# A change to a kernel

A Trainium2 kernel in raw Bass. Each change is traced through the code before it is run; then its result is given, and at the end why.

## The inputs

From the reference program:

~~~python
D_MODEL = 1024
BATCH = 1
SEQ = 1024
DEPTH = 1
DEC_BATCH = 1
DEC_SEQ = 64
PAST_LEN = 512
CHUNK = 64
HEAD_DIM = 64
A_HEADS = 8
A_KV = 2
IDX_HEADS = 4
IDX_DIM = 64
TOPK_MAX = 256
Q_BLOCK = 128
B_HEADS = 8
B_KV = 2
WINDOW = 128
W_CHUNKS = WINDOW // CHUNK
A_WIDTH = A_HEADS * HEAD_DIM
B_WIDTH = B_HEADS * HEAD_DIM
N_BUCKETS = 32
MAX_DISTANCE = 1024
EPS = 1e-6
NEG = -1e30
COL_NAMES = ('a_q', 'a_k', 'a_v', 'a_z', 'i_q', 'i_k', 'i_w', 'b_q', 'b_k', 'b_v', 'b_z', 'g_a', 'g_b')
COL_SIZES = (A_WIDTH, A_KV * HEAD_DIM, A_KV * HEAD_DIM, A_WIDTH, IDX_HEADS * IDX_DIM, IDX_DIM, IDX_HEADS,
             B_WIDTH, B_KV * HEAD_DIM, B_KV * HEAD_DIM, B_WIDTH, D_MODEL, D_MODEL)
IN_WIDTH = sum(COL_SIZES)
kernel_name = 'hybrid_dsa_swa_stream_step'
_drawn_inputs = setup_inputs
def setup_inputs(seed: int = 0) -> dict:
    key = jax.random.key(seed)
    ks = jax.random.split(key, 22)
    f32 = jnp.float32
    def nrm(k, shape, s=1.0):
        return s * jax.random.normal(k, shape, f32)
    wc = min(WINDOW, PAST_LEN)
    return {
        'x_prompt': nrm(ks[0], (BATCH, SEQ, D_MODEL)),
        'x_sample': nrm(ks[1], (DEC_BATCH, DEC_SEQ, D_MODEL)),
        'cache_a_k': nrm(ks[2], (DEPTH, DEC_BATCH, PAST_LEN, A_KV, HEAD_DIM)),
        'cache_a_v': nrm(ks[3], (DEPTH, DEC_BATCH, PAST_LEN, A_KV, HEAD_DIM)),
        'cache_a_ik': nrm(ks[4], (DEPTH, DEC_BATCH, PAST_LEN, IDX_DIM)),
        'cache_b_k': nrm(ks[5], (DEPTH, DEC_BATCH, wc, B_KV, HEAD_DIM)),
        'cache_b_v': nrm(ks[6], (DEPTH, DEC_BATCH, wc, B_KV, HEAD_DIM)),
        'c_prompt': nrm(ks[7], (BATCH, D_MODEL)),
        'c_sample': nrm(ks[8], (DEC_BATCH, D_MODEL)),
        'norm_g': 1.0 + nrm(ks[9], (DEPTH, D_MODEL), 0.05),
        'w_ada': nrm(ks[10], (DEPTH, D_MODEL, 3 * D_MODEL), 0.5 * D_MODEL ** -0.5),
        'b_ada': nrm(ks[11], (DEPTH, 3 * D_MODEL), 0.01),
        'w_in': nrm(ks[12], (DEPTH, D_MODEL, IN_WIDTH), D_MODEL ** -0.5),
        'a_q_norm': 1.0 + nrm(ks[13], (DEPTH, HEAD_DIM), 0.05),
        'a_k_norm': 1.0 + nrm(ks[14], (DEPTH, HEAD_DIM), 0.05),
        'b_q_norm': 1.0 + nrm(ks[15], (DEPTH, HEAD_DIM), 0.05),
        'b_k_norm': 1.0 + nrm(ks[16], (DEPTH, HEAD_DIM), 0.05),
        'b_sinks': nrm(ks[17], (DEPTH, B_HEADS)),
        'rel_bias': nrm(ks[18], (N_BUCKETS, A_HEADS + B_HEADS), 0.5),
        'w_oa': nrm(ks[19], (DEPTH, A_WIDTH, D_MODEL), A_WIDTH ** -0.5),
        'w_ob': nrm(ks[20], (DEPTH, B_WIDTH, D_MODEL), B_WIDTH ** -0.5),
        'w_out': nrm(ks[21], (DEPTH, D_MODEL, D_MODEL), D_MODEL ** -0.5),
    }
def setup_inputs(seed=0):
    import zlib
    import numpy as np
    out = dict(_drawn_inputs(seed))
    spreads = {}
    factors = {'cache_a_k': 5.068,
     'cache_a_v': 3.998,
     'cache_a_ik': 4.492,
     'b_ada': 4.099,
     'a_q_norm': 8.0,
     'b_q_norm': 43.38,
     'b_sinks': 64.0,
     'rel_bias': 6.302}
    for name, (base, spread) in spreads.items():
        noise = np.random.default_rng([zlib.crc32(name.encode()), seed]).standard_normal(out[name].shape)
        drawn = base * np.exp(spread * noise) if base else spread * noise
        out[name] = jnp.asarray(drawn.astype(out[name].dtype))
    for name, factor in factors.items():
        out[name] = (out[name] * factor).astype(out[name].dtype)
    return out
~~~

## The kernel

This version passes the check below. Parts that the changes do not touch are left out, as marked.

~~~python
import concourse.bass as bass
from concourse import mybir
from contextlib import ExitStack
F32 = mybir.dt.float32
F32R = mybir.dt.float32r
BF16 = mybir.dt.bfloat16
I32 = mybir.dt.int32
ALU = mybir.AluOpType
ACT = mybir.ActivationFunctionType
AX = mybir.AxisListType
D = 1024
KD = D // 128
SEQ, DEC, PAST, WIN = 1024, 64, 512, 128
TOK = SEQ + DEC
NT = SEQ // 128 + 1
SAMPLE = NT - 1
HD = 64
# ... lines 18 to 25 left out
BIAS_L = 1151
EPS = 1e-6
SBUF0 = 16512
def rows_of(t):
    return DEC if t == SAMPLE else 128
# ... lines 31 to 34 left out
def build_program(nc, t):
    ctx = ExitStack()
    with ctx:
        def at(name, shape, dt, offset):
            return nc.alloc_sbuf_tensor_at(name, shape, dt, offset=SBUF0 + offset)
        def sem(name):
            return ctx.enter_context(nc.semaphore(name))
        PS = ctx.enter_context(nc.psum_tensor("PS", [128, 8, 512], F32))
        def bank(b):
            return PS[:, b, :]
# ... lines 45 to 53 left out
        IKT = at("IKT", [128, 2, SEQ], F32R, XB + 17408)
        IKTS = at("IKTS", [128, 2, PAST + DEC], F32R, XB + 25600)
        STG2 = at("STG2", [128, 2, CW], F32, XB + 30208)
        STG = at("STG", [128, 3, CW], F32, XB)
# ... lines 58 to 60 left out
        SCB = XB + 34816
# ... lines 62 to 123 left out
        KTAS = at("KTAS", [128, 2, 2, PAST + DEC], F32R, 57344)
        QKV = at("QKV", [128, 2, NAT_W], F32, WB)
        QS = at("QS", [128, 16, 2, HD], F32R, WB + 12288)
        KS = at("KS", [128, 4, 4, HD], F32R, WB + 20480)
# ... lines 128 to 131 left out
        KTBS = at("KTBS", [128, 2, 2, WIN + DEC], F32R, 118784)
# ... lines 133 to 142 left out
        PT = [at("PT0", [128, 1024], F32, SCB + 8192), at("PT1", [128, 1024], F32, SCB + 12288),
              at("PT2", [128, 1024], F32, XB + 18432)]
        KSC = at("KSC", [128, 2, 4, HD], F32R, SCB + 16384)
        ATS = at("ATS", [128, 2, 4, 128], F32, off[0])
# ... lines 147 to 173 left out
        btad = nc.dram_tensor("btad", [128, 8, 1024], F32).ap()
        btbd = nc.dram_tensor("btbd", [128, 8, 256], F32).ap()
# ... lines 176 to 200 left out
        gate_sb = sem("gate_sb")
# ... lines 202 to 236 left out
        zt_in = [sem(f"zt_in{i}") for i in range(2)]
# ... lines 238 to 252 left out
        tev_act = sem("tev_act")
        pv_pe = sem("pv_pe")
# ... lines 255 to 260 left out
        att_done = sem("att_done")
# ... lines 262 to 316 left out
        STG_Q = [p - NT for p in range(NP)]
# ... lines 318 to 328 left out
        UNITS = [(tt, br, h) for tt in range(NT) for br in range(2) for h in HEADS]
        NU = len(UNITS)
        OPROJ = [(0, 0), (0, 1), (1, 0), (1, 1), (0, 2), (1, 2)] + [(j, g) for j in range(2, KD) for g in range(3)]
        def unit_keys(u):
            tt, br, _ = UNITS[u]
            return keys_b(tt) if br else keys_of(tt)
        def paired(u):
            return unit_keys(u) <= 256
        PSLOT = []
        for u in range(NU):
            PSLOT.append(PSLOT[-1] if paired(u) and u % 2 else len(set(PSLOT)))
        def p_col(u, b):
            return 128 * (b + (u % 2) * ((unit_keys(u) + 127) // 128) * paired(u))
        def slot_free(u):
            return (max([v for v in range(u) if PSLOT[v] == PSLOT[u] - 3]) // 2 + 1) if PSLOT[u] >= 3 else 0
        S0, S1 = -23, NU + 9
        TP = {s: [] for s in range(S0, S1)}
        for s in range(S0, S1):
            if 0 <= s - 3 < NU and not paired(s - 3):
                for j in range((unit_keys(s - 3) + 511) // 512):
                    TP[s].append(("P", s - 3, j))
            if 0 <= s - 4 < NU and paired(s - 4) and s % 2 == 0:
                TP[s].append(("P", s - 4, 0))
        for tt in range(NT):
            base = 16 * (tt - 1)
            for j in range(4):
                TP[base + 9 + j].append(("Q", tt, j))
            for j in range(2):
                TP[base + 13 + j].append(("K", tt, j))
        for i in range(5):
            TP[16 * (2 + i) + 6].append(("C", i, 0))
        for g in range(2 * NT):
            TP[8 * g + 10].append(("R", g, 0))
        TQ = [(s, x) for s in range(S0, S1) for x in TP[s]]
        TIDX = {x: q for q, (_, x) in enumerate(TQ)}
        EARLY_T = 4
        assert all(TQ[n][1] == ("Q", 0, n) for n in range(EARLY_T))
        PREP0 = {16 * (tt - 1): tt for tt in range(NT)}
# ... lines 367 to 373 stand in the diff
        def k_stores(tt):
            return tt + 1 + (tt >= SAMPLE - 1) + (tt >= SAMPLE)
        EV = []
        for q, (_, x) in enumerate(TQ):
            if x[0] == "P" and unit_keys(x[1]) > 512:
                EV.append("SV"[x[2]])
            else:
                EV.append("V" if EV.count("V") <= EV.count("S") else "S")
        def evacs(q):
            return EV[:q + 1].count("V"), EV[:q + 1].count("S")
        def wait_evacs(eng, q):
            v, a = evacs(q)
            if v:
                eng.wait_ge(tev_dve, v)
            if a:
                eng.wait_ge(tev_act, a)
        def wait_evac(eng, q):
            eng.wait_ge(tev_dve if EV[q] == "V" else tev_act, evacs(q)[EV[q] == "S"])
        def last_t(u):
            return TIDX[("P", u - u % 2 * paired(u), (unit_keys(u) + 511) // 512 - 1)]
# ... lines 394 to 400 stand in the diff
                full, part = min(4, nk // 128), nk % 128 if nk < 512 else 0
                dst = PT[PSLOT[u] % 3][:, 512 * j:512 * (j + 1)].rearrange("p (b n) -> p b n", b=4)
                if slot_free(u):
                    eng.wait_ge(pv_pe, slot_free(u))
                if paired(u):
                    nb = full + (part > 0)
                    src = src[:, 0:2 * nb, :].rearrange("p (u b) n -> p u b n", u=2)
                    dst = dst[:, 0:2 * nb, :].rearrange("p (u b) n -> p u b n", u=2)
                    last = copy(dst[:, :, 0:full, 0:r], src[:, :, 0:full, 0:r])
                    if part:
                        last = copy(dst[0:part, :, full, 0:r], src[0:part, :, full, 0:r])
                else:
                    if full:
                        last = copy(dst[:, 0:full, 0:r], src[:, 0:full, 0:r])
                    if part:
                        last = copy(dst[0:part, full, 0:r], src[0:part, full, 0:r])
            elif x[0] == "Q":
                if x[1] == 1:
                    eng.wait_ge(min_done, 8)
                if x[1] >= 2:
                    eng.wait_ge(qk_pe, 16 * (x[1] - 1))
                r = rows_of(x[1])
                last = copy(QT[x[1] % 2][:, 4 * x[2]:4 * x[2] + 4, 0:r], src[:, :, 0:r])
            elif x[0] == "R":
                g, r = x[1], rows_of(x[1] // 2)
                if g >= 2:
                    eng.wait_ge(rdd_out[g % 2], 16 * (g // 2))
                last = copy(RDT[:, g % 2, 0:r], src[0:8, 0, 0:r])
            else:
                if x[0] == "C":
                    dst = KTAS[:, :, :, 128 * x[1]:128 * (x[1] + 1)] if x[1] < 4 else KTBS[:, :, :, 0:WIN]
                elif x[1] == SAMPLE:
                    dst = KTBS[:, :, :, WIN:WIN + DEC] if x[2] else KTAS[:, :, :, PAST:PAST + DEC]
# ... lines 434 to 440 stand in the diff
            link(nc.vector.tensor_scalar(i, v.bitcast(I32), 1, None, ALU.arith_shift_right))
            link(nc.vector.tensor_scalar(i, i, -1.0, float(0x5F3759DF), ALU.mult, ALU.add))
            for step in range(3):
                y = out if step else i.bitcast(F32)
                link(nc.vector.tensor_tensor(tmp, y, y, ALU.mult))
                link(nc.vector.tensor_tensor(tmp, tmp, v, ALU.mult))
                link(nc.vector.tensor_scalar(tmp, tmp, -0.5, 1.5, ALU.mult, ALU.add))
                link(nc.vector.tensor_tensor(out, y, tmp, ALU.mult))
        def token_scale(eng, k, a, b):
            for m0, m1, j in ((a, min(b, SEQ), 0), (SEQ, b, 1)):
                if m0 < m1:
                    x = XT[:, k, m0:m1]
                    if eng is nc.vector:
                        last = nc.vector.tensor_scalar(x, x, SCL[:, k, j:j + 1], MOD[:, k, j:j + 1], ALU.mult, ALU.add)
                    else:
                        last = nc.scalar.activation(x, x, ACT.Identity, scale=SCL[:, k, j:j + 1], bias=MOD[:, k, j:j + 1])
            return last
        w_all_v = t["w_all"].rearrange("(k p) n -> p k n", p=128)
        N_SMALL, N_LATE = 3, 4
        block = ctx.enter_context(nc.Block())
        @block.sync
        def _(sp):
# ... lines 463 to 485 left out
            def xn_load(tt):
                src = t["x_sample"] if tt == SAMPLE else t["x_prompt"][tcols(tt), :]
                sp.dma_start(XNAT[tt][0:rows_of(tt), :], src).then_inc(x_in[tt], 16)
# ... lines 489 to 491 left out
            for dst, src in ((IDF[:], t["ident"]), (NG[:], t["ng_cols"]), (BADA[:], t["bada_cols"])):
                sp.dma_start(dst, src).then_inc(consts_in, 16)
            for tt in range(4, NT):
                xn_load(tt)
            for k in range(KD):
                wada_load(0, k)
                if k == 2:
                    for dst, src in ((RELB[:], t["rel_bias"]), (ONEH[:], t["onehot"]), (GAM[:], t["gammas"]), (SINK[:], t["sinks"])):
                        sp.dma_start(dst, src).then_inc(late_in, 16)
# ... lines 501 to 513 left out
            for i in range(ITEMS):
                if i < NT:
                    r = rows_of(i)
                    sp.wait_ge(idx_evac, i + 1)
                    dst = t["sa_ik"] if i == SAMPLE else t["pa_ik"][tcols(i), :]
                    sp.dma_start(dst, NIDX[0:r, i % 2, 256:320]).then_inc(ik_out[i % 2], 16)
# ... lines 520 to 528 left out
            for p, (c, j, w) in enumerate(PIECES):
# ... lines 530 to 551 left out
                if p == ZP[GK]:
                    sp.wait_ge(gate_sb, 1)
                    for b in range(4):
                        sp.dma_start(gated[:, 256 * b:256 * (b + 1)], GSB[32 * b:32 * b + 2, :]).then_inc(gated_out, 16)
                if c == NCH - 1 and j == 0:
# ... lines 557 to 563 left out
                    for dst, src in ((t["pa_v"], snat[0:SEQ, 640:768]), (t["sa_v"], snat[SEQ:TOK, 640:768]),
# ... lines 565 to 568 left out
                        sp.dma_start(dst, src).then_inc(copy_out, 16)
# ... lines 570 to 584 left out
            for dst, src in ((CK[:, 0:4, :], t["cache_ak"].rearrange("(n p) c -> p n c", p=128)), (CK[:, 4, :], t["cache_bk"]),
# ... lines 586 to 588 left out
                sp.dma_start(dst, src).then_inc(rest_in, 16)
# ... lines 590 to 608 left out
                for b in range(2):
                    sp.dma_start(GT[:, (i + 2) % 3, b, 0:gn], gz[D * (1 + b) + 128 * j:D * (1 + b) + 128 * (j + 1), g0:g0 + gn]).then_inc(g_in[i % 3], 16)
            def early_loads():
                sp.wait_ge(qs_lo, NT)
                sp.wait_ge(tr_pe, TIDX[("K", SAMPLE, 1)] + 1)
                sp.wait_ge(k_out, 16 * k_stores(SAMPLE))
                sp.wait_ge(xn4_ready, NT)
                z_load(0)
                z_load(1)
                for j in range(2):
                    o_load(j)
            for s in range(S0, S1):
                if s == NU - 14:
                    early_loads()
                if s == NU + 1:
                    sp.wait_ge(exp_done, NU)
                    g_load(0)
                if s == 13:
                    sp.dma_start(BTA[:, :, 0:768], btad[:, :, 0:768]).then_inc(bta_in, 16)
                tt = prep(s, LOAD_AT)
# ... lines 629 to 636 stand in the diff
                    sp.dma_start(ATS[:, g % 2, :, 0:r],
                                 gz[512 * (g % 2):512 * (g % 2) + 512, tcols(g // 2)].rearrange("(b p) n -> p b n", p=128)).then_inc(zt_in[g % 2], 16)
                if s in RB_AT:
                    g = RB_AT[s]
                    r = rows_of(g // 2)
                    wait_evac(sp, TIDX[("R", g, 0)])
                    sp.dma_start(rdd[g, :, 0:r], RDT[:, g % 2, 0:r]).then_inc(rdd_out[g % 2], 16)
                if s - 1 in RB_AT:
                    g = RB_AT[s - 1]
                    r = rows_of(g // 2)
                    sp.wait_ge(rdd_out[g % 2], 16 * (g // 2 + 1))
                    if g >= 1:
                        sp.wait_ge(zr_done, g)
                    for kv in range(2):
                        sp.dma_start(RB[HD * kv:HD * (kv + 1), :, 0:r],
                                     bass.AP(rdd.tensor, 1024 * g + 512 * kv, [[0, HD], [128, 4], [1, r]])).then_inc(rb_in, 16)
                tt = prep(s, SPLIT_AT)
                if tt is not None:
                    r = rows_of(tt)
                    if tt >= 1:
                        sp.wait_ge(xn4_ready, tt + 1)
                        dst = t["sa_k"] if tt == SAMPLE else t["pa_k"][tcols(tt), :]
                        sp.dma_start(dst, XNB[0:r, 8:10, :]).then_inc(k_out, 16)
# ... lines 660 to 663 left out
                if s in OUT_AT:
                    g = OUT_AT[s]
                    tt, br = g // 2, g % 2
                    sp.wait_ge(zr_done, g + 1)
                    sp.dma_start(attd[512 * br:512 * (br + 1), tcols(tt)].rearrange("(b p) n -> p b n", p=128),
                                 ATS[:, g % 2, :, 0:rows_of(tt)]).then_inc(att_out[g % 2], 16)
# ... lines 670 to 692 left out
            def x_load(i):
# ... lines 694 to 698 left out
                src = t["x_sample"] if tt == SAMPLE else t["x_prompt"][tcols(tt), :]
                sp.dma_start(XR[0:rows_of(tt), i % 3, :], src[:, YW * c:YW * (c + 1)]).then_inc(xr_in[i % 3], 16)
# ... lines 701 to 704 left out
            for i in range(NYC * NT):
# ... lines 706 to 710 left out
                dst = t["y_sample"] if tt == SAMPLE else t["y_prompt"][tcols(tt), :]
                sp.dma_start(dst[:, YW * c:YW * (c + 1)], YO[0:rows_of(tt), i % 3, :]).then_inc(y_out[i % 3], 16)
# ... lines 713 to 723 left out
        def _(pool):
# ... lines 725 to 756 left out
            for p, (c, j, w) in enumerate(PIECES):
                if c == 1:
                    continue
                if w[0] == "z":
# ... lines 761 to 765 left out
                    nc.gpsimd.tensor_tensor(STG[:, q % 3, 0:gn], ZS[:, z % 2, 0:gn], ZC[:, z % 2, 0:gn], ALU.mult).then_inc(z_pool, 1)
# ... lines 767 to 774 left out
            for s in range(S0, S1):
                tt = prep(s, NORM_AT)
                if tt is not None:
# ... lines 778 to 780 left out
                    for g, (c0, h0, n) in enumerate(((0, 0, 8), (512, 8, 2), (768, 10, 8), (1280, 18, 2))):
                        last = nc.gpsimd.tensor_tensor(
                            XG[0:r, h0:h0 + n, :], q[:, c0:c0 + 64 * n].rearrange("p (h d) -> p h d", h=n),
                            GAM[0:r, g:g + 1, :].broadcast_to([r, n, HD]), ALU.mult)
# ... lines 785 to 789 left out
                    nc.gpsimd.tensor_tensor(XNB[0:r, :, :], XG[0:r, :, :],
                                            RYQ[0:r, 20 * tt:20 * tt + 20].unsqueeze(2).broadcast_to([r, 20, HD]), ALU.mult).then_inc(xn4_ready, 1)
                tt = prep(s, SPLIT_AT)
                if tt is not None:
                    r = rows_of(tt)
                    if tt >= 1:
                        pool.wait_ge(tr_pe, TIDX[("K", tt - 1, 1)] + 1)
                    for br in range(2):
                        ry = RYQ[0:r, 20 * tt + 10 * br:20 * tt + 10 * br + 10]
                        nc.gpsimd.tensor_tensor(QS[0:r, 8 * br:8 * br + 8, 0, :], XG[0:r, 10 * br:10 * br + 8, :],
                                                ry[:, 0:8].unsqueeze(2).broadcast_to([r, 8, HD]), ALU.mult)
                        for d in range(2):
                            last = nc.gpsimd.tensor_tensor(KS[0:r, 2 * br:2 * br + 2, d, :], XG[0:r, 10 * br + 8:10 * br + 10, :],
                                                           ry[:, 8:10].unsqueeze(2).broadcast_to([r, 2, HD]), ALU.mult)
                    last.then_inc(qs_hi, 1)
                    pool.wait_ge(qs_hi, tt + 1)
                    for br in range(2):
                        nc.gpsimd.tensor_tensor(QS[0:r, 8 * br:8 * br + 8, 1, :], XNB[0:r, 10 * br:10 * br + 8, :],
                                                QS[0:r, 8 * br:8 * br + 8, 0, :].bitcast(F32), ALU.subtract)
                    for b in range(2):
                        for br in range(2):
                            last = nc.gpsimd.tensor_tensor(KS[0:r, 2 * br:2 * br + 2, 2 + b, :], XNB[0:r, 10 * br + 8:10 * br + 10, :],
                                                           KS[0:r, 2 * br:2 * br + 2, 0, :].bitcast(F32), ALU.subtract)
                    last.then_inc(qs_lo, 1)
                if s == NU + 2:
                    wo_low(0)
                if s in ZR_AT:
                    g = ZR_AT[s]
                    r = rows_of(g // 2)
                    pool.wait_ge(att_done, g + 1)
                    pool.wait_ge(rb_in, 32 * (g + 1))
                    z = ATS[:, g % 2, :, 0:r]
                    nc.gpsimd.tensor_tensor(z, z, RB[:, :, 0:r], ALU.mult).then_inc(zr_done, 1)
                if s in CACHE_STEP:
                    i = CACHE_STEP[s]
                    pool.wait_ge(cache_hi, i + 1)
                    for b in range(2):
                        last = nc.gpsimd.tensor_tensor(KSC[:, :, 2 + b, :], CK[:, i, :].rearrange("p (h d) -> p h d", h=2),
                                                       KSC[:, :, 0, :].bitcast(F32), ALU.subtract)
                    last.then_inc(cache_lo, 1)
            wo_low(1)
            for i in range(3 * KD):
                j, g = OPROJ[i]
                g0, gn = GROUPS[g]
                pool.wait_ge(m_hi, i + 1)
                nc.gpsimd.tensor_tensor(ML[:, j, g0:g0 + gn], TM[:, i % 2, 2, 0:gn], MH[:, j, g0:g0 + gn].bitcast(F32), ALU.subtract).then_inc(m_lo, 1)
                if g == 2 and j + 2 < KD:
                    pool.wait_ge(ow_hi, j + 3)
                    nc.gpsimd.tensor_tensor(WOL[j % 2][:], ORAW[:, j % 2, :, :], WOH[j % 2][:].bitcast(F32), ALU.subtract).then_inc(ow_lo, 1)
                if g == 1 and 2 <= j < 6:
                    q = j - 2
                    pool.wait_ge(u_hi, 2 * (q + 1))
                    nc.gpsimd.tensor_tensor(UL[0][:, 2 * q:2 * q + 2, :], UQ[q % 2][:], UH[0][:, 2 * q:2 * q + 2, :].bitcast(F32), ALU.subtract).then_inc(u_lo, 2)
# ... lines 843 to 854 left out
        def _(act):
# ... lines 856 to 877 left out
            for q in range(2 * NT):
                tt, half = q // 2, q % 2
                r = rows_of(tt)
                act.wait_ge(xt_pe, q + 1)
                nc.scalar.activation(XT[:, 4 * half:4 * half + 4, tcols(tt)],
                                     bank(q % 2).rearrange("p (k n) -> p k n", k=4)[:, :, 0:r], ACT.Copy).then_inc(xt_evac, 1)
            def idx_out(i):
# ... lines 885 to 889 left out
                nc.scalar.activation(NIDX[0:r, i % 2, :], bank(ibank(i))[0:r, 0:IDX_W], ACT.Copy).then_inc(idx_evac, 1)
# ... lines 891 to 912 left out
            def relus(tt):
                for h in range(4):
# ... lines 915 to 917 left out
                    v = PS[0:r, 4 + 2 * (n % 2):6 + 2 * (n % 2), :].rearrange("p b n -> p (b n)")[:, 0:nk]
                    nc.scalar.activation(v, v, ACT.Relu, scale=HD ** -0.5 * 0.5).then_inc(relu_done, 1)
            def nat_evac(c, j, p):
                r = rows_of(j)
                dst = STG2[0:r, p % 2, :] if c == 1 else STG[0:r, STG_Q[p] % 3, :]
                if c == 1 and p >= 2:
                    act.wait_ge(stg2_out[p % 2], 16 * (p // 2))
                nc.scalar.activation(dst, bank(pbank(p))[0:r, :], ACT.Copy).then_inc(nat_copied, 1)
                act.wait_ge(nat_copied, p + 1)
                blocks = [b for b in range(8) if (8 * (c - 1) + b) % 12 < 10]
                for b in blocks:
                    f = 8 * (c - 1) + b
                    head = 10 * (f // 12) + f % 12
                    v = bank(pbank(p))[0:r, HD * b:HD * (b + 1)]
                    last = nc.scalar.activation(v, v, ACT.Square, accum_out=SSQ[0:r, 20 * j + head:20 * j + head + 1])
                last.then_inc(piece_ev, 1)
            for i in range(ITEMS + 1):
# ... lines 935 to 947 left out
                if i >= 1:
# ... lines 949 to 953 left out
                    if j < NT:
                        nc.scalar.activation(IQT[:, :, tcols(j)], bank(2).rearrange("p (h n) -> p h n", h=4)[:, :, 0:r], ACT.Copy)
                    if j < SAMPLE:
                        dst = IKT[:, :, tcols(j)]
                    elif j == SAMPLE:
                        dst = IKTS[:, :, PAST:PAST + DEC]
                    else:
                        dst = IKTS[:, :, 128 * (j - NT):128 * (j - NT + 1)]
                    nc.scalar.activation(dst, bank(3)[:, 0:256].rearrange("p (h n) -> p h n", h=2)[:, :, 0:r], ACT.Copy).then_inc(idx_tev, 1)
# ... lines 963 to 965 left out
            def bias_table(j):
                if j < 4:
                    cols, dst, first = slice(256 * j, 256 * j + 256), btad, 127 + 256 * j
                else:
                    cols, dst, first = slice(0, 256), btbd, 8 * BIAS_L + 895
                act.wait_ge(bvd_out, 16)
                nc.scalar.dma_start(dst[:, :, cols].rearrange("p h j -> h p j"),
                                    bass.AP(bvd.tensor, first, [[BIAS_L, 8], [-1, 128], [1, 256]])).then_inc(bias_out, 16)
            for p, (c, j, w) in enumerate(PIECES):
# ... lines 975 to 982 left out
                else:
                    gn = GROUPS[w[2]][1]
                    if w[0] == "g":
                        nc.scalar.activation(STG[:, q % 3, 0:gn], bank(pbank(p))[:, 0:gn], ACT.Sigmoid).then_inc(piece_ev, 1)
                    else:
# ... lines 988 to 990 left out
                        nc.scalar.activation(ZS[:, z % 2, 0:gn], bank(pbank(p))[:, 0:gn], ACT.Sigmoid)
                        nc.scalar.activation(ZC[:, z % 2, 0:gn], bank(pbank(p))[:, 0:gn], ACT.Copy).then_inc(piece_ev, 1)
                        if z == GK:
                            act.wait_ge(wgate_pe, GK)
                            nc.scalar.activation(GSB[:], bank(6)[:, 0:D // 4], ACT.Copy).then_inc(gate_sb, 1)
# ... lines 996 to 999 left out
                if c == NCH - 1 and j == 9:
                    t_evac(act, nc.scalar.copy, TQ[1][1], tev_act)
            def attention_high(g, half):
                g0, gn = GROUPS[g]
                act.wait_ge(z_in[g], 16)
                ks = slice(4 * half, 4 * half + 4)
                nc.scalar.activation(ZH[:, ks, g0:g0 + gn], ZST[g][:, ks, :], ACT.Copy).then_inc(az_hi, 1)
            for s in range(S0, S1):
# ... lines 1008 to 1012 left out
                for x in TP[s]:
                    if EV[TIDX[x]] == "S" and TIDX[x] != 1:
                        t_evac(act, nc.scalar.copy, x, tev_act)
                if 0 <= s < NU:
                    u = s
                    tt, br, h = UNITS[u]
                    r, nk = rows_of(tt), unit_keys(u)
                    act.wait_ge(min_done, u + 1)
                    nc.scalar.activation(PB[u % NPB][0:r, 0:nk], PB[u % NPB][0:r, 0:nk], ACT.Exp, scale=-1.0,
                                         bias=NM[0:r, br, h:h + 1], accum_out=DEN[0:r, br, h:h + 1]).then_inc(exp_done, 1)
                if s == NU - 3:
                    act.wait_ge(oraw_in[0], 16)
                    act.wait_ge(qk_pe, NU - 16)
                    nc.scalar.activation(WOH[0][:], ORAW[:, 0, :, :], ACT.Copy).then_inc(ow_hi, 1)
                if s in (NU - 1, NU + 1):
                    act.wait_ge(min_done, NU - 8)
                    attention_high(0, int(s == NU + 1))
                if s % 16 == 0 and 16 <= s <= NU:
# ... lines 1031 to 1040 left out
            act.wait_ge(min_done, NU)
            act.wait_ge(pv_pe, NU // 2)
            for half in range(2):
                attention_high(1, half)
            act.wait_ge(oraw_in[1], 16)
            nc.scalar.activation(WOH[1][:], ORAW[:, 1, :, :], ACT.Copy).then_inc(ow_hi, 1)
            for i in range(3 * KD):
# ... lines 1048 to 1051 left out
                if i == 1:
                    for half in range(2):
                        attention_high(2, half)
# ... lines 1055 to 1067 left out
        def _(dve):
# ... lines 1069 to 1078 left out
            V.tensor_tensor(CSIL[:, :, 0:2], CS[:], CG[:], ALU.mult).then_inc(c_ready, 1)
            dve.wait_ge(ss_set, 1)
            for a, b in ((0, 4), (4, NT)):
                for tt in range(a, b):
# ... lines 1083 to 1086 left out
                    link(V.tensor_tensor_reduce(out=SQJ[0:r, :], in0=XNAT[tt][0:r, :], in1=XNAT[tt][0:r, :], scale=1.0,
                                                scalar=0.0, op0=ALU.mult, op1=ALU.add, accum_out=SS[0:r, tt:tt + 1]))
                dve.wait_ge(sq_act, len([tt for tt in SQ_ACT if tt < b]))
                rsqrt_chain(link, RY[:, a:b], SS[:, a:b], RV[:, a:b], RI[:, a:b], RT[:, a:b], 1.0 / D)
                for tt in range(a, b):
                    r = rows_of(tt)
                    V.tensor_scalar(XNAT[tt][0:r, :], XNAT[tt][0:r, :], RY[0:r, tt:tt + 1], None, ALU.mult).then_inc(xn_ready, 1)
# ... lines 1094 to 1097 left out
            V.tensor_scalar(NSINK[:], SINK[:], -1.0, None, ALU.mult)
            V.memset(SSQ[:], 1.0)
            for i in range(3):
                n = min(512, BIAS_L - 512 * i)
                dve.wait_ge(bias_pe, i + 1)
                V.tensor_scalar(BV[:, 512 * i:512 * i + n], bank((4, 5, 7)[i])[0:16, 0:n], -1.0, None, ALU.mult).then_inc(bias_sb, 1)
            def modulation(f):
                ks = slice(4 * f, 4 * f + 4)
                dve.wait_ge(ada_done, f + 1)
                V.tensor_copy(MROW[:, f, :], bank(2 + f)[:, 0:256]).then_inc(mrow_ready, 1)
                dve.wait_ge(mod_pe, f + 1)
                rows = bank(6 + f)[:, 0:256].rearrange("p (b c m) -> p c b m", b=2, c=4)
# ... lines 1110 to 1115 left out
                V.scalar_tensor_tensor(out=SCL[:, ks, :], in0=MOD[:, 8 + 4 * f:12 + 4 * f, :], scalar=1.0,
                                       in1=NG[:, ks].unsqueeze(2).broadcast_to([128, 4, 2]), op0=ALU.add, op1=ALU.mult).then_inc(scl_ready, 1)
# ... lines 1118 to 1145 left out
            def scores(tt):
                r, nk = rows_of(tt), keys_of(tt)
                out = SC[0:r, SOFF[tt]:SOFF[tt] + nk]
                for h in range(4):
                    n = SHEADS.index((tt, h))
                    v = PS[0:r, 4 + 2 * (n % 2):6 + 2 * (n % 2), :].rearrange("p b n -> p (b n)")[:, 0:nk]
                    dve.wait_ge(relu_done, n + 1)
                    if h == 0:
                        last = V.tensor_scalar(out, v, IW[0:r, tt, 0:1], None, ALU.mult)
                    else:
                        dve.wait_ge(acc_done, n)
                        last = V.scalar_tensor_tensor(out=out, in0=v, scalar=IW[0:r, tt, h:h + 1], in1=out, op0=ALU.mult, op1=ALU.add)
# ... lines 1158 to 1179 left out
            def mask(tt):
                r, nk = rows_of(tt), keys_of(tt)
                V.tensor_scalar(MASK[0:r, MOFF[tt]:MOFF[tt] + nk], SC[0:r, SOFF[tt]:SOFF[tt] + nk],
                                -2.0e38, NEG_BIG, ALU.is_gt, ALU.mult).then_inc(mask_done, 1)
# ... lines 1184 to 1204 left out
            V.tensor_scalar(ry, ry, -HD ** -0.5, None, ALU.mult).then_inc(rms_ready, 1)
# ... lines 1206 to 1209 left out
                dve.wait_ge(az_hi, q + 1)
                V.tensor_tensor(ZL[:, ks, g0:g0 + gn], ZST[g][:, ks, :], ZH[:, ks, g0:g0 + gn].bitcast(F32), ALU.subtract).then_inc(az_lo, 1)
            for s in range(S0, S1):
                if s == NU + 3:
                    dve.wait_ge(qk_pe, NU)
                    attention_low(0)
                if s == NU + 6:
                    attention_low(1)
                if s == 0:
                    dve.wait_ge(gated_out, 64)
                    dve.wait_ge(kva_in, 32)
                    for i in range(3):
                        dve.wait_ge(stg_out[i], 16 * NST[i])
                    dve.wait_ge(mask_done, NT)
                if s == 6:
                    dve.wait_ge(kvb_in, 32)
                    V.memset(BTB[0:CHUNK, :, 192:256], NEG_BIG)
                    link(V.memset(BTB[CHUNK:128, :, 0:64], NEG_BIG))
                if s == 16:
# ... lines 1229 to 1234 stand in the diff
                    r, nk = rows_of(tt), unit_keys(u)
                    if br == 0:
                        j0 = 384 if tt == SAMPLE else 896 - 128 * tt
                        bias, init = BTA[0:r, h, j0:j0 + nk] if tt else BT0[:, h, :], 3.0e38
                    else:
                        j0 = 128 if tt == 0 else 0
                        bias, init = BTB[0:r, h, j0:j0 + nk], NSINK[0:r, h:h + 1]
                    dve.wait_ge(qk_pe, u + 1)
                    if u >= NPB:
                        dve.wait_ge(tr_pe, last_t(u - NPB) + 1)
                    v = PS[0:r, 2 * (u % 2):2 * (u % 2) + 2, :].rearrange("p b n -> p (b n)")[:, 0:nk]
                    V.tensor_tensor_reduce(out=PB[u % NPB][0:r, 0:nk], in0=v, in1=bias, scale=1.0, scalar=init,
                                           op0=ALU.add, op1=ALU.min, accum_out=NM[0:r, br, h:h + 1]).then_inc(min_done, 1)
                if s % 16 == 0 and 16 <= s <= NU:
                    g = s // 16 - 1
                    r = rows_of(g)
                    dve.wait_ge(min_done, 16 * (g + 1))
                    if g >= 1:
                        dve.wait_ge(sink_act, g)
                    V.tensor_tensor(SD[0:r, :], NM[0:r, 1, :], SINK[0:r, :], ALU.add).then_inc(sink_sum, 1)
                for x in TP[s]:
                    if EV[TIDX[x]] == "V":
                        t_evac(dve, V.tensor_copy, x, tev_dve)
                if s % 8 == 1 and 9 <= s <= NU + 1:
                    g = s // 8 - 1
                    tt, br = g // 2, g % 2
                    r = rows_of(tt)
                    dve.wait_ge(exp_done, 8 * (g + 1))
                    if br:
                        dve.wait_ge(sink_act, tt + 1)
                        link(V.tensor_tensor(DEN[0:r, 1, :], DEN[0:r, 1, :], ES[0:r, 0, :], ALU.add))
# ... lines 1266 to 1278 stand in the diff
            for i in range(3 * KD):
                j, g = OPROJ[i]
                gn = GROUPS[g][1]
                dve.wait_ge(o_pe, i + 1)
                dve.wait_ge(g_in[i % 3], 32 * (i // 3 + 1))
                if i >= 2:
                    dve.wait_ge(m_lo, i - 1)
                V.tensor_tensor(TM[:, i % 2, 0, 0:gn], bank(2 * (i % 2))[:, 0:gn], GT[:, (i + 2) % 3, 0, 0:gn], ALU.mult)
                link(V.tensor_tensor(TM[:, i % 2, 1, 0:gn], bank(2 * (i % 2) + 1)[:, 0:gn], GT[:, (i + 2) % 3, 1, 0:gn], ALU.mult))
                V.tensor_tensor(TM[:, i % 2, 2, 0:gn], TM[:, i % 2, 0, 0:gn], TM[:, i % 2, 1, 0:gn], ALU.add).then_inc(m_dve, 1)
                if i == 1:
                    for q in range(4, 6):
                        attention_low(q)
            dve.wait_ge(gate_in, 32)
            for i in range(NYC * NT):
                c, tt = i // NT, i % NT
                r = rows_of(tt)
                dve.wait_ge(y_pe, i + 1)
                if i >= 3:
                    dve.wait_ge(y_add, i - 2)
                V.tensor_tensor(YT[0:r, i % 3, :], bank(4 + i % 3)[0:r, 0:YW],
                                GATE[0:r, int(tt == SAMPLE), YW * c:YW * (c + 1)], ALU.mult).then_inc(y_mul, 1)
        @block.tensor
        def _(pe):
            T = nc.tensor
            def three(out, wh, wl, mh, ml, first, last):
                T.matmul(out, wh, mh, start=first, stop=False)
                T.matmul(out, wh, ml, start=False, stop=False)
                return T.matmul(out, wl, mh, start=False, stop=last)
            def ada(f, k):
                pe.wait_ge(wada_in[f][k], 16)
                for c in range(4):
                    last = T.matmul(PS[32 * c:32 * c + 32, 2 + f, 0:256], CSIL[:, k, :], WADA[f][k][:, 256 * c:256 * (c + 1)],
# ... lines 1312 to 1314 left out
            def mod_transposes(f):
                pe.wait_ge(mrow_ready, f + 1)
                for b in range(2):
                    last = T.transpose(bank(6 + f)[:, 128 * b:128 * (b + 1)], MROW[:, f, 128 * b:128 * (b + 1)], IDF[:])
                last.then_inc(mod_pe, 1)
            def project(i, f):
# ... lines 1321 to 1326 left out
                for k in range(4 * f, 4 * f + 4):
                    last = three(bank(ibank(i))[0:r, 0:IDX_W], HH[:, k, tcols(i)], HL[:, k, tcols(i)],
# ... lines 1329 to 1331 left out
            def ada_gate(k):
# ... lines 1333 to 1335 left out
                for c in range(4):
                    w = WGATE[k % 2][:, 256 * c:256 * (c + 1)] if k < KD else WGATE[k % 2][0:1, 256 * c:256 * (c + 1)]
                    last = T.matmul(PS[32 * c:32 * c + 32, 6, 0:256], CSIL[:, k, :] if k < KD else ONE[:], w,
                                    start=(k == 0), stop=(k == GK - 1))
                last.then_inc(wgate_pe, 1)
            def bias_rows(i):
                n = min(512, BIAS_L - 512 * i)
                T.matmul(bank((4, 5, 7)[i])[0:16, 0:n], RELB[:], ONEH[:, 512 * i:512 * i + n], start=True, stop=True).then_inc(bias_pe, 1)
            def x_transposes(tt):
                r = rows_of(tt)
                pe.wait_ge(xn_ready, tt + 1)
                for half in range(2):
                    q = 2 * tt + half
                    if q >= 2:
                        pe.wait_ge(xt_evac, q - 1)
                    for b in range(4):
                        k = 4 * half + b
                        last = T.transpose(bank(q % 2)[:, 128 * b:128 * b + r], XNAT[tt][0:r, 128 * k:128 * (k + 1)], IDF[0:r, 0:r])
# ... lines 1354 to 1375 left out
            def score_head(tt, h):
# ... lines 1377 to 1381 left out
                for b in range(0, nk, 512):
                    m = min(512, nk - b)
                    out = PS[0:r, 4 + 2 * (n % 2) + b // 512, 0:m]
                    for part in range(2):
                        last = T.matmul(out, IQT[:, h, tcols(tt)], keys[:, part, b:b + m], start=(part == 0), stop=(part == 1))
                last.then_inc(score_pe, 1)
            def piece(p, quarters=range(4)):
# ... lines 1389 to 1401 left out
                for k in range(2 * quarters[0], 2 * quarters[-1] + 2):
                    if w[0] == "nat":
                        last = three(bank(pbank(p))[0:rows_of(j), :], HH[:, k, tcols(j)], HL[:, k, tcols(j)],
                                     H[:, k, :], L[:, k, :], k == 0, k == KD - 1)
                    else:
                        g0, gn = GROUPS[w[2]]
                        bc = slice(128 * w[1], 128 * (w[1] + 1))
                        last = three(bank(pbank(p))[:, 0:gn], H[:, k, bc], L[:, k, bc],
# ... lines 1410 to 1421 left out
            for i in range(ITEMS + 1):
# ... lines 1423 to 1429 left out
                if i >= 1:
                    j = i - 1
                    r = rows_of(j) if j < NT else 128
                    pe.wait_ge(idx_lo, j + 1)
                    if j >= 1:
                        pe.wait_ge(idx_tev, j)
                    slot = IN2[j % 2]
                    for h in range(6):
                        if h < 4 and j >= NT:
                            continue
                        dst = bank(2)[:, 128 * h:128 * h + r] if h < 4 else bank(3)[:, 128 * (h - 4):128 * (h - 4) + r]
                        last = T.transpose(dst.bitcast(F32R), slot[0:r, h, :, :].rearrange("p a d -> p (a d)"), IDR[0:r, 0:r])
                    last.then_inc(idx_t, 1)
                    p = i - NAT0 if 0 <= i - NAT0 < NT else None
                    if j == 2:
                        pe.wait_ge(idx_evac, NAT0)
                    if 2 <= j < SAMPLE:
                        score(j, p)
                    elif p is not None:
                        piece(p)
# ... lines 1450 to 1458 stand in the diff
                    r, nk = rows_of(tt), unit_keys(u)
                    pe.wait_ge(exp_done, u + 1 + paired(u))
                    for v in (u, u + 1)[0:1 + paired(u)]:
                        for b in range(4 * x[2], min(4 * x[2] + 4, (nk + 127) // 128)):
                            m, c = min(128, nk - 128 * b), p_col(v, b) % 512
                            last = T.transpose(out[0:m, c:c + r], PB[v % NPB][0:r, 128 * b:128 * b + m], IDF[0:r, 0:r])
                elif x[0] == "R":
                    g, r = x[1], rows_of(x[1] // 2)
                    pe.wait_ge(rden_done, g + 1)
                    last = T.transpose(out[0:8, 0:r], RDEN[0:r, g % 2, :], IDF[0:r, 0:r])
                else:
                    if x[0] == "C":
                        r = 128
                        pe.wait_ge(cache_lo, x[1] + 1)
                        src = [KSC[:, kv, 2 * p:2 * p + 2, :] for kv in range(2) for p in range(2)]
                    else:
                        r = rows_of(x[1])
                        pe.wait_ge(qs_lo, x[1] + 1)
                        if x[0] == "Q":
                            src = [QS[0:r, 4 * x[2] + b, :, :] for b in range(4)]
                        else:
                            src = [KS[0:r, 2 * x[2] + kv, 2 * p:2 * p + 2, :] for kv in range(2) for p in range(2)]
                    for b in range(4):
                        last = T.transpose(out[:, 128 * b:128 * b + r].bitcast(F32R), src[b].rearrange("p a d -> p (a d)"), IDR[0:r, 0:r])
# ... lines 1483 to 1491 left out
            for s in range(S0, S1):
# ... lines 1493 to 1500 left out
                if 0 <= s < NU:
                    u = s
                    tt, br, h = UNITS[u]
# ... lines 1504 to 1508 left out
                    if br == 0:
                        keys, k0 = (KTAS if tt == SAMPLE else KTA), 0
                    else:
                        keys, k0 = (KTBS, 0) if tt == SAMPLE else (KTB, 128 * max(tt - 1, 0))
                    for b in range(0, nk, 512):
                        m = min(512, nk - b)
                        out = PS[0:r, 2 * (u % 2) + b // 512, 0:m]
                        for part in range(2):
                            last = T.matmul(out, QT[tt % 2][:, 8 * br + h, 0:r], keys[:, h // 4, part, k0 + b:k0 + b + m],
                                            start=(part == 0), stop=(part == 1 and br == 1))
                        if br == 0:
                            last = T.matmul(out, IDB[0:r, 0:r], MASK[0:r, MOFF[tt] + b:MOFF[tt] + b + m], start=False, stop=True)
                    last.then_inc(qk_pe, 1)
                for x in TP[s]:
                    if TIDX[x] >= EARLY_T:
                        transposes(x)
                if 0 <= s - 4 < NU and s % 2 == 1:
                    u = s - 5
                    tt, br, h = UNITS[u]
# ... lines 1528 to 1535 stand in the diff
                        for kv in range(2):
                            half = slice(HD * kv, HD * (kv + 1))
                            if br == 0:
# ... lines 1539 to 1545 stand in the diff
                j, g = OPROJ[i]
                g0, gn = GROUPS[g]
                if g == 0:
                    pe.wait_ge(ow_lo, j + 1)
                if j == 0:
                    pe.wait_ge(az_lo, 2 * (g + 1))
                if i >= 2:
                    pe.wait_ge(m_dve, i - 1)
                for b in range(2):
                    for k in range(4 * b, 4 * b + 4):
                        last = three(bank(2 * (i % 2) + b)[:, 0:gn], WOH[j % 2][:, k, :], WOL[j % 2][:, k, :],
                                     ZH[:, k, g0:g0 + gn], ZL[:, k, g0:g0 + gn], k == 4 * b, k == 4 * b + 3)
                last.then_inc(o_pe, 1)
            for i in range(NYC * NT):
                c, tt = i // NT, i % NT
                if c == 0 and tt % 3 == 0:
                    pe.wait_ge(m_lo, 3 * (KD - 1) + tt // 3 + 1)
                if tt == 0:
                    pe.wait_ge(u_lo, KD * (c + 1))
                if i >= 3:
                    pe.wait_ge(y_mul, i - 2)
                for k in range(KD):
                    last = three(bank(4 + i % 3)[0:rows_of(tt), 0:YW], MH[:, k, tcols(tt)], ML[:, k, tcols(tt)],
# ... lines 1569 to 1577 left out
def kernel(**inputs):
# ... lines 1579 to 1589 left out
    def cols(v):
        return np.ascontiguousarray(v.reshape(-1, 128).T)
# ... lines 1592 to 1621 left out
~~~

## The check

Each version is built for the chip and then run in the instruction-level simulator with its race detector on. The run must end, and the outputs must be finite and agree with the reference within bounds. A version can fail by a data race, a semaphore race, a deadlock, NaN or inf, wrong values, a read of memory that it has not written, or a refusal by the build. The simulator fills memory that was never written with NaN and refuses most reads of bytes that still belong to an earlier tile.

## Change 1, to the kernel above

~~~diff
--- before.py
+++ after.py
@@ -367,7 +367,7 @@
         CACHE_STEP = {16 * (2 + i): i for i in range(5)}
         LOAD_AT, NORM_AT, SPLIT_AT = -7, -5, 2
         RB_AT = {8 * g + 11: g for g in range(2 * NT)}
-        FIN_AT = {8 * g + 13: g for g in range(2 * NT)}
+        FIN_AT = {8 * g + 12: g for g in range(2 * NT)}
         ZR_AT, OUT_AT = ({8 * g + (d if g < 2 * NT - 1 else e): g for g in range(2 * NT)} for d, e in ((16, 14), (17, 15)))
         def prep(s, after):
             return PREP0.get(s - after)
@@ -394,7 +394,7 @@
         def t_evac(eng, copy, x, done):
             q = TIDX[x]
             eng.wait_ge(tr_pe, q + 1)
-            src = bank(4 + q % 2).rearrange("p (b n) -> p b n", b=4)
+            src = bank(4 + q % 3).rearrange("p (b n) -> p b n", b=4)
             if x[0] == "P":
                 u, j = x[1], x[2]
                 r, nk = rows_of(UNITS[u][0]), unit_keys(u) - 512 * j
@@ -434,7 +434,7 @@
                 else:
                     dst = (KTB if x[2] else KTA)[:, :, :, tcols(x[1])]
                 r = rows_of(x[1]) if x[0] == "K" else 128
-                last = copy(dst, bank(4 + q % 2).rearrange("p (a b n) -> p a b n", a=2, b=2)[:, :, :, 0:r])
+                last = copy(dst, bank(4 + q % 3).rearrange("p (a b n) -> p a b n", a=2, b=2)[:, :, :, 0:r])
             last.then_inc(done, 1)
         def rsqrt_chain(link, out, ss, v, i, tmp, scale):
             link(nc.vector.tensor_scalar(v, ss, scale, EPS, ALU.mult, ALU.add))
@@ -629,8 +629,8 @@
                 if tt is not None and tt >= 2:
                     sp.wait_ge(xg_ready, tt - 1)
                     sp.dma_start(QKV[0:rows_of(tt), tt % 2, :], snat[tcols(tt), :]).then_inc(qkv_in[tt % 2], 16)
-                if s % 8 == 1 and 9 <= s < NU + 8:
-                    g = s // 8 - 1
+                if s % 8 == 4 and 4 <= s < NU:
+                    g = s // 8
                     r = rows_of(g // 2)
                     if g >= 2:
                         sp.wait_ge(att_out[g % 2], 16 * (g // 2))
@@ -1229,6 +1229,13 @@
                     dve.wait_ge(kvc_in, 32)
                 if s == 32:
                     dve.wait_ge(bta_in, 16)
+                if s in FIN_AT:
+                    g = FIN_AT[s]
+                    r = rows_of(g // 2)
+                    dve.wait_ge(pv_pe, 4 * (g + 1))
+                    dve.wait_ge(zt_in[g % 2], 16 * (g // 2 + 1))
+                    z = ATS[:, g % 2, :, 0:r]
+                    V.tensor_tensor(z, bank(7).rearrange("p (b n) -> p b n", b=4)[:, :, 0:r], z, ALU.mult).then_inc(att_done, 1)
                 if 0 <= s < NU:
                     u = s
                     tt, br, h = UNITS[u]
@@ -1266,13 +1273,6 @@
                     if g >= 2:
                         dve.wait_ge(tr_pe, TIDX[("R", g - 2, 0)] + 1)
                     V.reciprocal(RDEN[0:r, br, :], DEN[0:r, br, :]).then_inc(rden_done, 1)
-                if s in FIN_AT:
-                    g = FIN_AT[s]
-                    r = rows_of(g // 2)
-                    dve.wait_ge(pv_pe, 4 * (g + 1))
-                    dve.wait_ge(zt_in[g % 2], 16 * (g // 2 + 1))
-                    z = ATS[:, g % 2, :, 0:r]
-                    V.tensor_tensor(z, bank(6 + g % 2).rearrange("p (b n) -> p b n", b=4)[:, :, 0:r], z, ALU.mult).then_inc(att_done, 1)
             attention_low(2)
             dve.wait_ge(zr_done, 2 * NT)
             attention_low(3)
@@ -1450,9 +1450,11 @@
             score(SAMPLE, NT)
             def transposes(x):
                 q = TIDX[x]
-                if q >= 2:
-                    wait_evac(pe, q - 2)
-                out = bank(4 + q % 2)
+                if q == 2:
+                    pe.wait_ge(gate_sb, 1)
+                if q >= 3:
+                    wait_evac(pe, q - 3)
+                out = bank(4 + q % 3)
                 if x[0] == "P":
                     u = x[1]
                     tt = UNITS[u][0]
@@ -1528,8 +1530,8 @@
                     r, nk = rows_of(tt), unit_keys(u)
                     wait_evacs(pe, last_t(u + 1))
                     g = 2 * tt + br
-                    if h == 0 and g >= 2:
-                        pe.wait_ge(att_done, g - 1)
+                    if h == 0 and g >= 1:
+                        pe.wait_ge(att_done, g)
                     kb = (nk + 127) // 128
                     for b in range(kb):
                         m = min(128, nk - 128 * b)
@@ -1539,7 +1541,7 @@
                                 v = VAS[0:m, b, half] if tt == SAMPLE else VA[0:m, b, half] if tt else VA0[:, half]
                             else:
                                 v = VBS[0:m, b, half] if tt == SAMPLE else VB[0:m, max(tt - 1, 0) + b, half]
-                            last = T.matmul(PS[half, 6 + br, 128 * h:128 * h + r], v, PT[PSLOT[u + kv] % 3][0:m, p_col(u + kv, b):p_col(u + kv, b) + r],
+                            last = T.matmul(PS[half, 7, 128 * h:128 * h + r], v, PT[PSLOT[u + kv] % 3][0:m, p_col(u + kv, b):p_col(u + kv, b) + r],
                                             start=(b == 0), stop=(b == kb - 1))
                     last.then_inc(pv_pe, 1)
             for i in range(3 * KD):
~~~

### Trace

1. The diff, hunk by hunk.
   - `FIN_AT` moves from 8g+13 to 8g+12.
   - `t_evac` reads bank `4 + q % 3` (two places), so banks 4, 5, 6.
   - Sync loads ATS[g%2] at s = 8g+4 in place of 8g+9 (`zt_in`, `att_out`).
   - The DVE finish moves to the top of the step and reads bank 7 for both branches (`pv_pe`, `zt_in`, `att_done`).
   - `transposes` writes bank `4 + q % 3`, waits for evacuation q-3, and waits `gate_sb` at q == 2.
   - PV waits `att_done` g from g >= 1 and writes bank 7.

2. Transpose rotation. q=0,1,2,3,4,5 use banks 4,5,6,4,5,6. At q=3 PE runs `wait_evac(pe, 0)`: EV[0] is "V", so tev_dve >= 1. q=4 waits for evacuation 1 (EV "S", tev_act >= 1) and q=5 for evacuation 2 (tev_dve >= 2). A middle q=100 has bank 5, last used by q=97, and waits for 97. Each count is raised by one engine in TQ order, and the completion increment sits on the copy itself. ACT takes q=1 early and skips it later with `TIDX[x] != 1`, so its order holds. All three bank expressions changed together. A DVE or ACT copy of q is in a different bank from q+1 and q+2, so there is no bank conflict.

3. First use of bank 6, q=2. It was written by the gate matmuls `PS[32 * c:32 * c + 32, 6, 0:256]` and is read by ACT into GSB with `gate_sb` attached. PE waits `gate_sb` 1, which follows that read and, through `wgate_pe, GK`, all gate matmuls. Can this wait deadlock, given that the first four transposes run early? q=0 already waits `qs_lo` 1, which Pool raises at s=-14, after its whole piece loop. That loop multiplies every z piece from ACT's ZS and ZC. ACT issues the `gate_sb` copy right after z == GK and before the next z piece. `ZP[GK]` exists, and z has 8 column blocks times 3 groups, 24 pieces. With KD = 8 weight rows plus one bias row GK is 9, so pieces z=10..23 follow. By the time q=0 passes, ACT has gone by the gate copy. No cycle. `pbank` is left out, so whether a late piece uses bank 6 cannot be read here; the gate accumulates there across z pieces.

4. PV into one bank. Pairs u=8g, 8g+2, 8g+4, 8g+6 run at PE steps 8g+5, 8g+7, 8g+9, 8g+11, four `pv_pe` increments. FIN g waits `pv_pe` 4(g+1), at DVE step 8g+12. Group g+1 starts at PE step 8g+13 and waits `att_done` g+1. g=0 writes at s=5..11, FIN at 12, g=1 from 13. g=17 writes at 141..147, FIN at 148, below S1 = 153. The wait stands at h == 0, before the first matmul of a group, and PE completes matmuls in program order. A read of bank 7 and a write to it are thus ordered both ways. All four column blocks are rewritten. Each half is two quadrants and each (h, kv) group closes before the next `start` in its quadrants, so cleared bits harm nothing open.

5. First PV at s=5 in bank 7, previously first used at s=13. Earlier readers there are the score reads of banks 6 and 7 on DVE and ACT. DVE's S loop is later in program order, and PE has waited `tev_dve` and `exp_done` before s=5, both raised after those reads. Closed.

6. Deadlock around FIN, now at the top of the DVE step. DVE 8g+12 needs PE 8g+11. PE PV there needs `wait_evacs(pe, last_t(8g+7))`; that P is in TP[8g+10], paired or not, so DVE and ACT have it before step 8g+12. The QK waits before 8g+11 are left out, but a two-slot score buffer needs the min of unit 8g+9, which DVE issued two steps earlier. R for g at 8g+10 needs `rden_done` g+1, given at DVE step 8g+9.

7. PT slot waits. Unpaired unit 8g+9 is evacuated at 8g+12 with slot-3 pair 8g+4, pv count 4g+3, PE 8g+9. Unit 8g+10 at 8g+13 needs 4g+4, PE 8g+11. Unit 8g+11 at 8g+14 needs 4g+5, which is PE 8g+13, which needs `att_done` g+1 from DVE 8g+12, already behind. Paired unit 8g+8 at 8g+12 needs pair 8g+2, count 4g+2. At a switch from unpaired to paired, unit 8g+10 at 8g+14 needs unit 8g+6, count 4g+4. At the reverse switch unit 8g+10 at 8g+13 needs pair 8g+6, count 4g+4. No cycle, on ACT either.

8. The ATS load. s = 4, 12, ..., 140 gives g = 0..17, the same 18 loads as 9..145. Load g >= 2 waits `att_out[g%2]` 16*(g//2); store g-2 is issued at 8g+1, earlier on the same queue. Its source chain: pool at 8g waits `att_done` g-1 (FIN at 8g-4) and `rb_in` 32(g-1) (RB issued at 8g-4). FIN g at 8g+12 waits `zt_in` 16*(g//2+1). Load g+2 cannot be issued until store g finished, so no increment is mixed up. The full multiple of 16 is waited, which the Trainium skill's DMA page requires for landed data.

9. Does the earlier load lose an order on gz or on the bytes under ATS? Between steps 4 and 9 the printed sync waits are only `xg_ready, tt - 1` = 1 at s=9, already implied by `xn4_ready` 2 at s=2, since Pool normalizes in order. For g=1, s=12 against 17, the printed waits between are `rdd_out` of sync's own store. Thus the printed waits that order the loads are the same. Lines 660 to 663 and the waits after the z stores are left out.

10. Sync stall test: at s = 8g+4 the load comes before RB g-1, which waits `zr_done` g-1 (pool step 8g, FIN g-2 at 8g-4). At s=8g+3 it waits for the evacuation of R g-1, at step 8g+2. Neither depends on FIN g or later. Final group: RB at 148, ZR at 150, OUT at 151, the last two after FIN 148.

11. Operands: FIN has one PSUM input, one SBUF input and an SBUF output on VectorE, legal by the skill's PSUM page; `z` in place is elementwise. Later users of banks 4 to 6: the y matmuls wait `m_lo`, which follows `m_hi` and `m_dve`, both after every DVE and ACT evacuation. Output projection uses banks 0 to 3.

12. Weighing. No printed line leaves a fault. The riskiest new access is PV group g+1 overwriting the single bank 7 while DVE may read group g; `pe.wait_ge(att_done, g)` closes it, and bank 6 is closed by `gate_sb`. The residual risk is in the unprinted `pbank` and the unprinted sync lines. The forecast is that the version passes.

Verdict before the run: it passes the check (chance of passing: 88 in 100).

### Result

The version passed the check. It also gave the right result on a Trainium2 chip.

## Why change 1 passed

A near version failed with a data race:

~~~text
PsumBankConflict: PSUM bank conflict (core 0): DVE READ(PS) and the earlier PE WRITE(PS) both use PSUM bank 7, partitions 0-31, and nothing orders them: the earlier instruction is PE instruction #2984 and engine DVE is only synchronized with PE instructions through #2983.
Prior Instruction I-8854 :  PE Matmult wait:S[tev_act]>=4 out=[dt.float32@PS_set+3712:[[4096, 64], [1, 128]]] in=[dt.float32@PT1_163_set:[[1024, 128], [1, 128]], dt.float32@VA0_146_set:[[128, 128], [1, 64]]] start_tensor_calc=True stop_tensor_calc=True tile_size=(128, 64) tile_position=(0, 0) 
[cut]
~~~

From that version to this one (the hunks that bear on the fault; one other is left out):

~~~diff
--- before.py
+++ after.py
@@ -368,6 +368,5 @@
         LOAD_AT, NORM_AT, SPLIT_AT = -7, -5, 2
         RB_AT = {8 * g + 11: g for g in range(2 * NT)}
-        FINS = [4] * (2 * NT)
-        FIN_AT = {8 * g + 2 * i + 7: (g, i) for g in range(2 * NT) for i in range(4)}
+        FIN_AT = {8 * g + 12: g for g in range(2 * NT)}
         ZR_AT, OUT_AT = ({8 * g + (d if g < 2 * NT - 1 else e): g for g in range(2 * NT)} for d, e in ((16, 14), (17, 15)))
         def prep(s, after):
@@ -1231,4 +1230,11 @@
                 if s == 32:
                     dve.wait_ge(bta_in, 16)
+                if s in FIN_AT:
+                    g = FIN_AT[s]
+                    r = rows_of(g // 2)
+                    dve.wait_ge(pv_pe, 4 * (g + 1))
+                    dve.wait_ge(zt_in[g % 2], 16 * (g // 2 + 1))
+                    z = ATS[:, g % 2, :, 0:r]
+                    V.tensor_tensor(z, bank(7).rearrange("p (b n) -> p b n", b=4)[:, :, 0:r], z, ALU.mult).then_inc(att_done, 1)
                 if 0 <= s < NU:
                     u = s
@@ -1268,12 +1274,4 @@
                         dve.wait_ge(tr_pe, TIDX[("R", g - 2, 0)] + 1)
                     V.reciprocal(RDEN[0:r, br, :], DEN[0:r, br, :]).then_inc(rden_done, 1)
-                if s in FIN_AT:
-                    g, i = FIN_AT[s]
-                    r = rows_of(g // 2)
-                    n = 4 // FINS[g]
-                    dve.wait_ge(pv_pe, sum(FINS[:g]) + i + 1)
-                    dve.wait_ge(zt_in[g % 2], 16 * (g // 2 + 1))
-                    z = ATS[:, g % 2, n * i:n * i + n, 0:r]
-                    V.tensor_tensor(z, bank(7)[:, 128 * i:128 * i + n * r].rearrange("p (b n) -> p b n", b=n), z, ALU.mult).then_inc(att_done, 1)
             attention_low(2)
             dve.wait_ge(zr_done, 2 * NT)
@@ -1533,6 +1531,6 @@
                     wait_evacs(pe, last_t(u + 1))
                     g = 2 * tt + br
-                    if g >= 1:
-                        pe.wait_ge(att_done, sum(FINS[:g - 1]) + h + 1)
+                    if h == 0 and g >= 1:
+                        pe.wait_ge(att_done, g)
                     kb = (nk + 127) // 128
                     for b in range(kb):
~~~

The riskiest point is bank 7, now the only PV bank: PE fills it and DVE reads it for every group. Two waits close it. `dve.wait_ge(pv_pe, 4 * (g + 1))` holds the whole-bank read until all four pairs of group g are written. `if h == 0 and g >= 1: pe.wait_ge(att_done, g)` then holds the first write of the next group until that read ends.

The near version finished in quarters. DVE waited only `sum(FINS[:g]) + i + 1` and read columns of quarter i, while no PE wait covered the write of the next quarter in that bank. For g = 0 PE had no `att_done` wait at all.

The message fits. 3712 - 7*512 = 128, so #2984 is the h = 1, kv = 0 write, while DVE is synchronized only through #2983. The DVE instruction is cut from the message; it is likely the quarter 0 read. The columns are disjoint, but the bank and partitions 0-31 are shared.

The deciding rule, in the message and the Trainium skill's PSUM page alike: two engines must be ordered per bank and quadrant, not per address. The page says hardware does not arbitrate and reports PSUM_COLLISION. The near version on a chip is not run.

The transpose rotation is kept by `wait_evac(pe, q - 3)` and, for bank 6, `gate_sb`.

The trace in hindsight. The forecast was right. Step 4 decided it: four `pv_pe` counts before the read, `att_done` g before the next group's h = 0 write. No conclusion is false, but step 5 lists the earlier readers of bank 7 too narrowly. DVE also reads that bank for the third bias row piece, `bank((4, 5, 7)[i])`, and in `modulation`, `bank(6 + f)` with f = 1. Both come before its S loop, so the order that the step found holds for them too. Recounted: FIN 17 at 148, S1 = 153, 18 ATS loads, slot counts 4g+4 and 4g+5, store g-2 at 8g+1. Steps 3, 6 and 9 leaned on left-out lines: `pbank`, the QK waits, and sync lines 660 to 663 with the waits after the z stores. GK = 9 was inferred. The pass settles in the simulator that these hide no conflict or deadlock; the chip run adds only one right result.

To carry over. When two PSUM banks are merged into one, check that the reader waits for the last write of the whole group and that the next group's first write waits for the reader. Disjoint columns of one bank and quadrant do not separate two engines.
